# A change to a kernel

A Trainium2 kernel in raw Bass. Each change is traced through the code before it is run; then its result is given, and at the end why.

## The inputs

From the reference program:

~~~python
D_MODEL = 2048
BATCH = 1
SEQ = 256
DEPTH = 1
MIX_WIDTH = D_MODEL
DIFF_WIDTH = MIX_WIDTH // 2
MLA_WIDTH = MIX_WIDTH - DIFF_WIDTH
DIFF_HEAD_DIM = 64
DIFF_V_DIM = 2 * DIFF_HEAD_DIM
DIFF_HEADS = DIFF_WIDTH // DIFF_V_DIM
DIFF_ROT_DIM = DIFF_HEAD_DIM // 4
ROPE_THETA = 500000.0
LAMBDA_INIT_STD = 0.1
MLA_V_DIM = 128
MLA_HEADS = MLA_WIDTH // MLA_V_DIM
MLA_NOPE_DIM = 128
MLA_ROPE_DIM = 64
MLA_ROPE_THETA = 10000.0
Q_LORA_RANK = D_MODEL // 4
KV_LORA_RANK = D_MODEL // 8
D_FF = 4 * D_MODEL
Q_BLOCK = 128
NORM_EPS = 1e-6
N_MOD = 6
DIFF_Q_COLS = DIFF_HEADS * 2 * DIFF_HEAD_DIM
DIFF_K_COLS = DIFF_HEADS * 2 * DIFF_HEAD_DIM
DIFF_V_COLS = DIFF_HEADS * DIFF_V_DIM
IN_COLS = DIFF_Q_COLS + DIFF_K_COLS + DIFF_V_COLS + Q_LORA_RANK + KV_LORA_RANK + MLA_ROPE_DIM
HEAD_DIM = 128
MOBA_HEADS = 8
MOBA_BLOCK = 256
MOBA_TOPK = 3
DSA_HEADS = 8
IDX_HEADS = 16
IDX_DIM = 64
DSA_TOPK_MAX = 256
D_FF_2 = 4 * D_MODEL
ROPE_THETA_2 = 10000.0
Q_CHUNK = 32
RMS_EPS = 1e-6
def setup_inputs(seed=0):
    out = dict(first_inputs(seed))
    for name, value in second_inputs(seed + 1).items():
        if name != "x":
            out[name + "_2"] = value
    return out
def setup_inputs(seed=0):
    import zlib
    import numpy as np
    out = dict(_drawn_inputs(seed))
    spreads = {}
    factors = {'g_norm_mix': 5.476,
     'lambda_q1': 3.966,
     'lambda_k1': 5.527,
     'lambda_q2': 8.0,
     'lambda_k2': 8.0,
     'g_diff_sub': 4.765,
     'g_q_a': 8.0,
     'g_kv_a': 6.742,
     'g_norm_ffn': 2.827,
     'g_pre_mix_2': 2.905,
     'g_post_mix_2': 16.339,
     'g_pre_ffn_2': 49.662,
     'g_post_ffn_2': 89.151}
    for name, (base, spread) in spreads.items():
        noise = np.random.default_rng([zlib.crc32(name.encode()), seed]).standard_normal(out[name].shape)
        drawn = base * np.exp(spread * noise) if base else spread * noise
        out[name] = __import__('jax').numpy.asarray(drawn.astype(out[name].dtype))
    for name, factor in factors.items():
        out[name] = (out[name] * factor).astype(out[name].dtype)
    return out
~~~

## The kernel

This version passes the check below. Parts that the changes do not touch are left out, as marked.

~~~python
from contextlib import ExitStack
import numpy as np
import concourse.bass as bass
from concourse import mybir
ALU = mybir.AluOpType
ACT = mybir.ActivationFunctionType
AX = mybir.AxisListType
F32 = mybir.dt.float32
F32R = mybir.dt.float32r
I32 = mybir.dt.int32
P = 128
D = 2048
S = 256
# ... lines 14 to 31 left out
NC = 512
CHUNK = CK * NC
# ... lines 34 to 51 left out
def constants():
# ... lines 53 to 74 left out
    parts = [("ident", np.eye(P)), ("ones", np.ones((P, P))), ("turn64", turn(64, 32)),
# ... lines 76 to 83 left out
    return np.ascontiguousarray(np.concatenate([m for _, m in parts], 1).astype(np.float32)), at
# ... lines 85 to 97 left out
def build(nc, A, out, at):
# ... lines 99 to 108 left out
    with ctx:
# ... lines 110 to 121 left out
        consts = sb("consts_sb", [P, at["inv_d"][1]])
# ... lines 123 to 137 left out
        ps = ctx.enter_context(nc.psum_tensor("ps", [P, 8, 512], F32))
        def const(name):
            a, b = at[name]
            return consts[:, a:b]
        ident, ones = const("ident"), const("ones")
# ... lines 143 to 150 left out
        mod_rows = work[:, 2, NC:2 * NC]
# ... lines 152 to 182 left out
        ada_used, acc_cleared, seg_reduced, mod_ready = (sem(n) for n in ("ada_used", "acc_cleared", "seg_reduced", "mod_ready"))
# ... lines 184 to 258 left out
        norm_at = {name: i for i, (name, _) in enumerate(NORMS)}
        block = ctx.enter_context(nc.Block())
        @block.sync
        def _(sp):
            def load(dst, src):
                sp.dma_start(dst, src).then_inc(consts_landed, 16)
            load(consts[:, :], A["consts"])
# ... lines 266 to 313 left out
            def slot(n, width=NC):
                return raw[n % RAW][:, 0:CK * width].rearrange("p (t n) -> p t n", n=width)
            def groups(n0, d, w, col, per, t0=0):
                for u in range(2):
                    for c in range(per):
                        n = n0 + u * per + c
                        chunk(n, d, (slot(n), w[:, bass.ds(t0 + CK * c, CK), bass.ds(col + u * NC, NC)]))
            def loop(phase, w, col, pairs, per=FULL):
                n0 = first[phase][0]
                with sp.Fori(0, pairs) as i:
                    groups(n0, i * (2 * per), w, i * (2 * NC) + col, per)
            w = tiled["w_in"]
            for pair in range(2):
                groups(2 * FULL * pair, 0, w, 2 * pair * NC, FULL)
            groups(first["v1"][0], 0, w, 4 * NC, FULL)
            for c in range(FULL):
                n = first["qlat"][0] + c
                chunk(n, 0, (slot(n), w[:, CK * c:CK * c + CK, 6 * NC:7 * NC]))
            for c in range(FULL):
                n = first["kvlat"][0] + c
                rows = w[:, CK * c:CK * c + CK, 7 * NC:7 * NC + 320]
# ... lines 335 to 343 left out
            for c in range(4):
                n = first["kvb"][0] + c
                chunk(n, 0, (slot(n), tiled["w_kv_b"][:, :, c * NC:(c + 1) * NC]))
            for p, (g, q, c) in enumerate(OUT1):
                n = first["out1"][0] + p
                chunk(n, 0, (slot(n), tiled["w_out"][:, CK * c:CK * c + CK, q * NC:(q + 1) * NC]))
                if 2 <= p < 2 * KT - 4:
                    scale_half(p + 4)
            def feed_forward(phase, w1, w2):
                n0 = first[phase][0]
                with sp.Fori(0, QUARTERS) as q:
                    with sp.Fori(0, 2) as i:
                        groups(n0, q * (8 * FULL) + i * (2 * FULL), w1, q * D + i * (2 * NC), FULL)
                    with sp.Fori(0, 2) as i:
                        groups(n0 + 4 * FULL, q * (8 * FULL) + i * (2 * FULL), w2, i * (2 * NC), FULL, q * KT)
# ... lines 359 to 361 left out
            groups(first["v2a"][0], 0, w, 4 * NC, FULL)
            groups(first["qi2"][0], 0, w, 12 * NC, FULL)
            for c in range(FULL):
                n = first["ki2"][0] + c
                rows = w[:, CK * c:CK * c + CK, 14 * NC:14 * NC + 80]
                chunk(n, 0, (slot(n, 144)[:, :, IDX_DIM:144], rows), (slot(n, 144)[:, :, 0:IDX_DIM], rows[:, :, 0:IDX_DIM]))
            loop("qk2b", w, 6 * NC, 2)
            groups(first["v2b"][0], 0, w, 10 * NC, FULL)
            loop("gates", w, 14 * NC + 80, 4)
# ... lines 371 to 374 left out
            for q in range(4):
                sp.wait_ge(y_copied, QT * (q + 1))
                sp.dma_start(out[0][:, q * NC:(q + 1) * NC].rearrange("(t p) n -> p t n", p=P), out_tok[:, :, q * NC:(q + 1) * NC])\
# ... lines 378 to 381 left out
        def _(pool):
# ... lines 383 to 437 left out
        def _(act):
# ... lines 439 to 481 left out
            def warm_root():
                nc.scalar.activation(work[:, 6, 1000:1002], ones[:, 0:2], ACT.Sqrt)
# ... lines 484 to 534 left out
            act.wait_ge(mod_ready, 2)
# ... lines 536 to 644 left out
            act.wait_ge(mod_ready, 5)
# ... lines 646 to 664 left out
            act.wait_ge(mod_ready, 8)
# ... lines 666 to 698 left out
            act.wait_ge(mod_ready, 11)
# ... lines 700 to 707 left out
        def _(dve):
# ... lines 709 to 732 left out
            def finish_row(seg):
                dve.wait_ge(seg_reduced, seg + 1)
                b = VEC["b_ada"] + seg * KT
                V.tensor_tensor(mods[:, seg * KT:(seg + 1) * KT].rearrange("p (j c) -> p j c", c=4),
                                ps[:, 7, :].rearrange("p (c j n) -> p n j c", c=4, j=4)[:, 0],
                                vecs[:, b:b + KT].rearrange("p (j c) -> p j c", c=4), ALU.add).then_inc(mod_ready, 1)
            def finish(seg):
                dve.wait_ge(seg_reduced, seg + 1)
                b = VEC["b_ada"] + seg * KT
                V.tensor_tensor(mods[:, seg * KT:(seg + 1) * KT], ps[:, 5 + seg % 3, 0:KT], vecs[:, b:b + KT], ALU.add).then_inc(mod_ready, 1)
# ... lines 743 to 809 left out
            def root(name, bank=4):
                dve.wait_ge(sum_spread, norm_at[name] + 1)
                inverse_root(ps[:, bank, 0:S], 1.0 / (norm_tiles[name] * P), rstd, rstd2, root_tmp)
# ... lines 813 to 862 left out
            def rope(x, cos, sin, bank=4):
                k, n = ropes[0], x.shape[1]
                ropes[0] += 1
                rot = ps[:, bank:bank + (n + 1) // 2, :].rearrange("p b (j n) -> p (b j) n", n=S)[:, 0:n, :]
# ... lines 867 to 914 left out
            dve.wait_ge(mod_ready, 2)
# ... lines 916 to 952 left out
            group(n0, g0, out=values(vtok(DV)[:, :, 0:NC]), after=diff_step(0, {1: rope_keys(0), 3: rope_keys(1)}))
            group(n0 + FULL, g0 + 1, out=values(vtok(DV)[:, :, NC:2 * NC]), after=diff_step(1, {3: lambda: finish_row(2)}))
# ... lines 955 to 1082 left out
            def third_sum():
                add_squares("ffn", 2)
                dve.wait_ge(mod_ready, 5)
# ... lines 1086 to 1101 left out
            dve.wait_ge(mod_ready, 5)
# ... lines 1103 to 1131 left out
            dve.wait_ge(mod_ready, 8)
# ... lines 1133 to 1174 left out
            def rotated_groups(phase, phase_v, q0, v0, m0, start=None, batches=lambda g: {}, after={}):
# ... lines 1176 to 1180 left out
                for u in range(2):
                    group(n0 + FULL * u, g0 + u, out=values(vtok(v0)[:, :, u * NC:(u + 1) * NC]), batches=batches(4 + u),
# ... lines 1183 to 1240 left out
            def post(name, bank, k):
# ... lines 1242 to 1245 left out
                for q in range(4):
                    tile = slice(4 * q, 4 * q + 4)
                    link(V.tensor_tensor(y[:, tile, :], y[:, tile, :], spread(ps[:, bank, 0:S], 4), ALU.mult))
# ... lines 1249 to 1256 left out
            dve.wait_ge(mod_ready, 11)
# ... lines 1258 to 1271 left out
            def last_segment():
                finish(11)
                dve.wait_ge(mod_ready, 12)
# ... lines 1275 to 1281 left out
        def _(pe):
            M = nc.tensor.matmul
# ... lines 1284 to 1286 left out
            def product(h, l, right, out, start, stop):
                M(out, h, right[:, 0:S], start=start, stop=False)
                M(out, h, right[:, S:2 * S], start=False, stop=False)
                return M(out, l, right[:, 0:S], start=False, stop=stop)
            def group(n, g, per=FULL, d=0, dg=0, src=acts, tile0=0, width=NC, places=(0, 1, 2, 3), fresh=None, middle=None, batches={},
# ... lines 1292 to 1318 left out
            def value_product(out, k, hw, lw, start, stop):
                for t in range(QT):
                    xh, xl = acts[:, k, t * P:(t + 1) * P], acts[:, k, S + t * P:S + (t + 1) * P]
                    M(out(t), xh, hw, start=start, stop=False)
                    M(out(t), xh, lw, start=False, stop=False)
                    last = M(out(t), xl, hw, start=False, stop=stop)
                return last
            def value_group(n, g, middle=None, batches={}, pairs=False, after={}):
                free(g)
                for c in range(FULL):
                    slot = (n + c) % SPLIT
                    pe.wait_ge(lo_ready, n + c + 1)
                    h = hi[slot][:, :].rearrange("p (t n) -> p t n", n=NC)
                    l = lo[slot][:, :].rearrange("p (t n) -> p t n", n=NC)
# ... lines 1333 to 1350 left out
            def turn(matrix, x, g, bank=4):
# ... lines 1352 to 1356 left out
                for b in range(0, n, 2):
                    m = min(2, n - b)
                    last = M(ps[:, bank + b // 2, 0:m * S], const(matrix), x[:, b:b + m, :], start=True, stop=True)
                last.then_inc(turned, 1)
            def reduce_segment(seg, acc):
                pe.wait_ge(ada_used, ADA * KT * (seg + 1))
                if seg >= 3:
                    pe.wait_ge(mod_ready, seg - 2)
                for t in range(KT):
                    last = M(ps[:, 5 + seg % 3, t:t + 1], ada_acc(acc)[:, t * P:(t + 1) * P], ones[:, 0:1], start=True, stop=True)
                last.then_inc(seg_reduced, 1)
            def spread_sum(name, bank=4):
# ... lines 1369 to 1374 left out
                for j in range(tiles):
                    last = M(ps[:, bank, 0:S], ones, sq_sum[:, j, :], start=j == 0, stop=j == tiles - 1)
# ... lines 1377 to 1379 left out
            for k, rows in enumerate(VEC_ROWS):
                m = sum(r for _, r in rows)
# ... lines 1382 to 1385 left out
            M(ps[:, 1, 0:S], ones[0:1, :], pos_f, start=True, stop=True).then_inc(pos_spread, 1)
            pe.wait_ge(lam_row, 1)
            M(ps[:, 2, 0:1], ones[0:1, :], lam_work[0:1, 133:134], start=True, stop=True).then_inc(lam_spread, 1)
# ... lines 1389 to 1399 left out
            for s in range(2):
                for k in range(KT):
                    n = KT * s + k
                    pe.wait_ge(start_landed[n % START], 16 * (n // START + 1))
                    for j in range(4):
                        last = M(ps[32 * j:32 * j + 32, 5 + s, :], silu_wide[:, k, :], start_ring[n % START][:, j * NC:(j + 1) * NC],
# ... lines 1406 to 1409 left out
            def turn_rows(seg):
                pe.wait_ge(rows_copied, seg + 1)
                if seg:
                    pe.wait_ge(mod_ready, seg)
# ... lines 1414 to 1416 left out
            def pair(p):
# ... lines 1418 to 1421 left out
                for j in range(4):
                    last = M(ps[32 * j:32 * j + 32, 6, :], silu_wide[:, k, :],
                             pair_tiles[p % 2][j // 2][:, (j % 2) * NC:(j % 2 + 1) * NC], start=k == 0, stop=k == KT - 1)
# ... lines 1425 to 1430 left out
            def diff_scores(i, t):
# ... lines 1432 to 1437 left out
                for j in range(4):
                    r, tile = slice(DIFF_DH * (j % 2), DIFF_DH * (j % 2 + 1)), 2 * i + j // 2
                    last = M(ps[:, 4 + j % 2, (j // 2) * S:(j // 2 + 1) * S], proj[r, DQ + tile, t * P:(t + 1) * P], proj[r, DK + tile, :],
# ... lines 1441 to 1448 left out
            def diff_values(i):
                pe.wait_ge(pT_ready, 2 * i + 2)
                pe.wait_ge(group_out, first["v1"][1] + 1 + i // 2)
                for j in range(2):
                    for kt in range(QT):
                        last = M(ps[:, 7, j * S:(j + 1) * S], vtok(DV)[:, kt, (2 * i + j) * P:(2 * i + j + 1) * P], diff_pT[:, kt, j, :],
# ... lines 1455 to 1484 left out
            value_group(n0 + FULL, g0 + 1, pairs=True, after=diff_step(1, {2: rows_2}, (mod_ready, 3)))
# ... lines 1486 to 1493 left out
            def head_sums():
                for h in range(2):
                    pe.wait_ge(dn_sq, h + 1)
                    for c in range(HEADS * QT // 2):
                        at = h * HEADS * QT // 2 + c
                        last = M(ps[:, 4, at:at + 1], work[:, h, c * P:(c + 1) * P], ones[:, 0:1], start=True, stop=True)
# ... lines 1500 to 1503 left out
            def head_spread():
                pe.wait_ge(mod_ready, 4)
                pe.wait_ge(roped, 6)
                for h in range(2):
                    pe.wait_ge(dn_diagonal, h + 1)
                    for b in range(2):
                        last = M(ps[:, 4 + 2 * h + b, :], ones, work[:, 2 + h, b * 512:(b + 1) * 512], start=True, stop=True)
# ... lines 1511 to 1518 left out
            for c in range(4):
# ... lines 1520 to 1528 left out
                for q in range(QT):
                    o = out[:, 2 + q, :].rearrange("p (h n) -> p h n", n=P)
                    for t in range(2):
                        xh, xl = acts[:, 12 + t, q * P:(q + 1) * P], acts[:, 12 + t, S + q * P:S + (q + 1) * P]
                        M(o, xh, h[:, t, :, 1, :], start=t == 0, stop=False)
                        M(o, xh, l[:, t, :, 1, :], start=False, stop=False)
                        last = M(o, xl, h[:, t, :, 1, :], start=False, stop=t == 1)
# ... lines 1536 to 1540 left out
            def mla_scores(i, t):
                b = mla_banks(i, t)
                for j in range(4):
                    o = b[:, j % 2, (j // 2) * S:(j // 2 + 1) * S]
                    r = slice(MLA_ROPE * (j % 2), MLA_ROPE * (j % 2 + 1))
                    M(o, proj[:, QN + 4 * i + j, t * P:(t + 1) * P], proj[:, KN + 4 * i + j, :], start=True, stop=False)
                    last = M(o, proj[r, QR + 2 * i + j // 2, t * P:(t + 1) * P], proj[r, KPE, :], start=False, stop=True)
# ... lines 1548 to 1555 left out
            def mla_values(i):
                pe.wait_ge(pT_ready, MLA0 + 2 * i + 2)
                o = mla_out(i)
                for j in range(4):
                    for kt in range(QT):
                        last = M(o[:, j, :], vtok(VM)[:, kt, (4 * i + j) * P:(4 * i + j + 1) * P], pT[:, kt, j, :],
                                 start=kt == 0, stop=kt == QT - 1)
                last.then_inc(pv_done, 1)
            def second_scores():
                mla_values(0)
                pe.wait_ge(group_out, first["out1"][1])
                mla_scores(1, 0)
            def second_tokens():
                pe.wait_ge(o_split, 2)
                mla_scores(1, 1)
            pe.wait_ge(roped, 7)
            pe.wait_ge(group_out, first["kvb"][1] + 2)
            pe.wait_ge(dn_normed, 2)
            mla_scores(0, 0)
            mla_scores(0, 1)
            hooks = {28: lambda: reduce_segment(4, 0), 3: lambda: mla_turn(0, 0), 4: lambda: mla_turn(0, 1), 6: second_scores, 9: second_tokens, 10: lambda: mla_turn(1, 0),
                     12: lambda: mla_turn(1, 1), 13: lambda: mla_values(1)}
            n0, g0 = first["out1"]
            split_ready = {0: 1, 16: 2, 18: 3}
            for p, (g, q, c) in enumerate(OUT1):
                if p == out1_first[g]:
                    free(g0 + g)
                if p in split_ready:
                    pe.wait_ge(o_split, split_ready[p])
                pe.wait_ge(lo_ready, n0 + p + 1)
                slot = (n0 + p) % SPLIT
                h = hi[slot][:, :].rearrange("p (t n) -> p t n", n=NC)
                l = lo[slot][:, :].rearrange("p (t n) -> p t n", n=NC)
                out = out_banks(g0 + g)
                for t in range(CK):
                    k = CK * c + t
                    for j in range(4):
                        js = slice(j * P, (j + 1) * P)
                        last = product(h[:, t, js], l[:, t, js], acts[:, k, :], out[:, j, :], p == out1_first[g] and t == 0 and j % 2 == 0,
                                       p == out1_last[g] and t == CK - 1 and j % 2 == 1)
                last.then_inc(weights_used, 1)
                if p in hooks:
                    hooks[p]()
            def step_scores(i, t):
                if i == 0:
                    pe.wait_ge(x_updated, 4)
                    pe.wait_ge(shift_roped, 8 + 2 + 1)
                    pe.wait_ge(ix_relu, BATCHES)
                    if t:
                        pe.wait_ge(mod_ready, 10)
                elif t:
                    pe.wait_ge(o_stored, 4 + i)
                b = step_banks(i, t)
                for j in range(4):
                    last = M(b[:, j % 2, (j // 2) * S:(j // 2 + 1) * S], proj[:, QUERY[i] + j, t * P:(t + 1) * P], proj[:, KEYS[i] + j, :],
                             start=True, stop=True)
                last.then_inc(scored, 1)
            def step_turn(i, t):
                pe.wait_ge(probs_ready, 2 * (STEP0 + i) + t + 1)
                b = step_banks(i, t)
                for kt in range(QT):
                    for j in range(4):
                        last = nc.tensor.transpose(b[:, kt, j * P:(j + 1) * P], scores[t][:, PLACE[j], kt * P:(kt + 1) * P], ident)
                last.then_inc(p_turned, 1)
            def step_values(i):
                pe.wait_ge(pT_ready, 2 * (STEP0 + i) + 2)
                pe.wait_ge(group_out, first["gates"][1])
                o, v = step_out(i), vtok((MV, SV)[i // 2])
                for j in range(4):
                    for kt in range(QT):
                        h = 4 * (i % 2) + j
                        last = M(o[:, j, :], v[:, kt, h * P:(h + 1) * P], pT[:, kt, j, :], start=kt == 0, stop=kt == QT - 1)
                last.then_inc(pv_done, 1)
            def step_hooks(i):
                def at_0():
                    if i == 0:
                        reduce_segment(9, 1)
                    step_scores(i, 0)
                return [{0: at_0, 2: lambda: step_scores(i, 1), 7: lambda: step_turn(i, 0)},
                        {0: lambda: step_turn(i, 1), 3: lambda: step_values(i)}]
            def stats(buf, begin, end, width=1, tile0=0):
                for j in range(4):
                    for t in range(QT):
                        right = ones[:, 0:1] if width == 1 else pair_cols[:, tile0 + j, :]
# ... lines 1640 to 1645 stand in the diff
                pe.wait_ge(sq_ready, piece0[name] + 4)
                stats(sq_piece[1], False, True).then_inc(stat_ready, 1)
            def piece_stats(name, q, width=1):
                pe.wait_ge(sq_ready, piece0[name] + q + 1)
                stats(stat_piece[q], q == 0, q == 3, width, 4 * q).then_inc(stat_read, 1)
            spreads = [0]
            def spread_root(out):
# ... lines 1653 to 1660 stand in the diff
                        group(n0 + FULL * u, g0 + u, FULL, dq * (8 * FULL) + i * (2 * FULL), dq * 8 + i * 2, fresh=fresh if u == 0 else None)
                with pe.Fori(0, 2) as i:
                    for u in range(2):
                        group(n0 + (4 + u) * FULL, g0 + 4 + u, FULL, dq * (8 * FULL) + i * (2 * FULL), dq * 8 + i * 2, src=f_acts,
                              fresh={KT - 4: (group_out, dq * 8 + (g0 + 4))} if u == 0 else None)
            def feed_forward(phase, name, after):
                n0, g0 = first[phase]
                with pe.Fori(0, QUARTERS - 1) as q:
                    quarter(n0, g0, q, normed_pieces(name))
                if phase == "ff1":
                    for seg in (5, 6, 7):
                        reduce_segment(seg, seg - 5)
                e = QUARTERS - 1
                n0, g0 = n0 + 8 * FULL * e, g0 + 8 * e
                with pe.Fori(0, 2) as i:
                    for u in range(2):
                        group(n0 + FULL * u, g0 + u, FULL, i * (2 * FULL), i * 2)
# ... lines 1678 to 1686 stand in the diff
                    pe.wait_ge(wi_copied, 1)
                else:
                    pe.wait_ge(ix_relu, b)
                for j in range(4):
                    h = h0 + j
                    r = slice(IDX_DIM * (h % 2), IDX_DIM * (h % 2 + 1))
                    last = M(ps[:, 6 + j % 2, (j // 2) * S:(j // 2 + 1) * S], proj[r, QI + h // 2, t * P:(t + 1) * P], tables[r, 3, :],
                             start=True, stop=True)
                last.then_inc(ix_scored, 1)
            def rotated_groups(phase, phase_v, q0, fresh=None, start=None, batches=lambda g: {}, after={}):
                n0, g0 = first[phase]
                for g in range(4):
                    group(n0 + FULL * g, g0 + g, fresh=fresh if g == 0 else None, batches=batches(g), after=after if g == 0 else {},
                          middle=None if g else start)
                n1, g1 = first[phase_v]
                for u in range(2):
                    value_group(n1 + FULL * u, g1 + u, batches=batches(4 + u))
            rotated_groups("qk2a", "v2a", MQ, normed_pieces("premix"), after={2: lambda: reduce_segment(8, 0)})
            n0, g0 = first["qi2"]
            for u in range(2):
                group(n0 + FULL * u, g0 + u)
            n0, g0 = first["ki2"]
            group(n0, g0, width=P + IDX_HEADS, places=(0, 2))
            def start_index():
                pe.wait_ge(group_out, first["ki2"][1] + 1)
                for t in range(QT):
                    last = nc.tensor.transpose(ps[:, 6, t * IDX_HEADS:(t + 1) * IDX_HEADS], tables[0:IDX_HEADS, 2, t * P:(t + 1) * P],
                                               ident[0:IDX_HEADS, 0:IDX_HEADS])
                last.then_inc(wi_turned, 1)
            rotated_groups("qk2b", "v2b", SQ, None, start_index, index_batches)
            n0, g0 = first["gates"]
            for g in range(2 * STEPS):
                group(n0 + g * FULL, g0 + g, after=step_hooks(g // 2)[g % 2])
# ... lines 1720 to 1734 stand in the diff
                    for j in range(4):
                        last = nc.tensor.transpose(ps[:, 4 * t + q, j * P:(j + 1) * P], xT[:, 4 * q + j, t * P:(t + 1) * P], ident)
                    last.then_inc(y_turned, 1)
_INS = ["x", "c", "positions", "w_ada", "b_ada", "g_norm_mix", "w_in", "lambda_q1", "lambda_k1", "lambda_q2", "lambda_k2",
        "g_diff_sub", "g_q_a", "w_q_b", "g_kv_a", "w_kv_b", "w_out", "g_norm_ffn", "w_ff1", "w_ff2", "g_final", "c_2",
        "w_ada_2", "b_ada_2", "g_pre_mix_2", "g_post_mix_2", "w_in_2", "w_moba_out_2", "w_dsa_out_2", "w_o_2",
        "g_pre_ffn_2", "g_post_ffn_2", "w_ff1_2", "w_ff2_2"]
def kernel(**inputs):
    import concourse.bacc as bacc
    from concourse.bass_utils import run_bass_kernel_spmd
    nc = bacc.Bacc("TRN2", target_bir_lowering=False, num_devices=1)
    arrays, aps = {}, {}
    table, at = constants()
    given = {name: np.ascontiguousarray(inputs[name]) for name in _INS}
    given["consts"] = table
    for name, a in given.items():
        arrays[f"in_{name}"] = a
        aps[name] = nc.dram_tensor(f"in_{name}", a.shape, mybir.dt.from_np(a.dtype), kind="ExternalInput").ap()
    out = nc.dram_tensor("out", (1, S, D), F32, kind="ExternalOutput").ap()
    build(nc, aps, out, at)
    r = run_bass_kernel_spmd(nc, [arrays], core_ids=[0])
    return r.results[0]["out"]
~~~

## The check

Each version is built for the chip and then run in the instruction-level simulator with its race detector on. The run must end, and the outputs must be finite and agree with the reference within bounds. A version can fail by a data race, a semaphore race, a deadlock, NaN or inf, wrong values, a read of memory that it has not written, or a refusal by the build. The simulator fills memory that was never written with NaN and refuses most reads of bytes that still belong to an earlier tile.

## Change 1, to the kernel above

~~~diff
--- before.py
+++ after.py
@@ -1640,6 +1640,9 @@
                         last = M(ps[:, 4, t * width:(t + 1) * width], buf[:, j, t * P:(t + 1) * P], right,
                                  start=begin and j == 0 and t == 0, stop=end and j == 3 and t == QT - 1)
                 return last
+            def stay_warm(bank, n):
+                for _ in range(n):
+                    M(ps[:, bank, :], ones, consts[:, 0:NC], start=True, stop=True)
             def added_stats(name):
                 pe.wait_ge(sq_added, adds0[name] + 2)
                 stats(sq_sum, True, False)
@@ -1653,8 +1656,11 @@
                 spreads[0] += 1
                 pe.wait_ge(rs_diagonal, spreads[0])
                 M(out, ones, diagonal.rearrange("p t n -> p (t n)"), start=True, stop=True).then_inc(rs_spread, 1)
+            stay_warm(6, 2)
             added_stats("ffn")
+            stay_warm(6, 1)
             spread_root(ps[:, 5, 0:S])
+            stay_warm(6, 3)
             def quarter(n0, g0, dq, fresh=None, last=False):
                 with pe.Fori(0, 2) as i:
                     for u in range(2):
@@ -1678,9 +1684,12 @@
                 for q in range(4):
                     group(n0 + (4 + q) * FULL, g0 + 4 + q, src=f_acts, fresh={KT - 4: (group_out, g0 + 4)} if q == 0 else None, after=after(q))
             feed_forward("ff1", "ffn", lambda q: {4: lambda: piece_stats("final", q - 1, 2)} if q else {})
+            stay_warm(6, 4)
             piece_stats("final", 3, 2)
+            stay_warm(6, 3)
             spread_root(ps[:, 5, 0:S])
             spread_root(ps[:, 4, 0:S])
+            stay_warm(6, 1)
             def index_batch(b):
                 t, h0 = b // 4, 4 * (b % 4)
                 if b == 0:
@@ -1720,15 +1729,24 @@
             loop("moba", 2, HALF, fresh={0: (o_split, 4), 4: (o_split, 5)})
             loop("dsa", 2, HALF, 8, fresh={0: (o_split, 6), 4: (o_split, 7)})
             loop("o2", 2, fresh={4 * q: (o_split, 8 + q) for q in range(4)})
+            stay_warm(7, 4)
             added_stats("post")
+            stay_warm(7, 1)
             spread_root(ps[:, 5, 0:S])
             reduce_segment(10, 2)
             for q in range(4):
                 piece_stats("preffn", q)
+                if q < 3:
+                    stay_warm(7, 1)
+            stay_warm(7, 1)
             spread_root(ps[:, 5, S:2 * S])
+            stay_warm(7, 3)
             feed_forward("ff2", "preffn", lambda q: {} if q else {3: lambda: reduce_segment(11, 0)})
+            stay_warm(6, 2)
             added_stats("postffn")
+            stay_warm(6, 1)
             spread_root(ps[:, 7, 0:S])
+            stay_warm(6, 2)
             for q in range(4):
                 pe.wait_ge(x_updated, 8 + q + 1)
                 for t in range(QT):
~~~

### Trace

1. The hunks, in order.
- Hunk 1 adds `stay_warm(bank, n)`. It issues n matmuls into the whole of `ps[:, bank, :]`, with `ones` stationary, `consts[:, 0:NC]` moving, `start=True, stop=True`, no wait and no increment.
- Hunk 2, after the out1 loop: bank 6 twice before `added_stats("ffn")`, once before `spread_root(ps[:, 5, 0:S])`, three times after it.
- Hunk 3, after `feed_forward("ff1", ...)`: bank 6, four, three and one time around `piece_stats` and the two spreads.
- Hunk 4, after o2: bank 7 around the post and preffn statistics. After ff2: bank 6 twice, once and twice.

2. Operands. `ones` is 128 by 128 fp32. `consts[:, 0:NC]` is 512 columns, and the output is 512 fp32 words, exactly one 2 KiB bank. `ps` is `[P, 8, 512]`, so indices 6 and 7 exist. The whole of `consts` arrives in one DMA, `load(consts[:, :], A["consts"])`, and earlier matmuls already use `ones` and `ident` from it. The end of the table (`at["inv_d"][1]`) is on an unprinted line, but four 128-column parts reach 512, and three are printed before further ones. Legality closes here.

3. Do the new matmuls break an accumulation? `added_stats` runs its statistics group over bank 4, and `piece_stats` keeps one open in bank 4 across q = 0..3. `spread_root` writes banks 5, 4 or 7. Each `stay_warm` has `first_mm` in bank 6 or 7. The zero region is that one bank, so bank 4's bits survive. The single `stay_warm(7, 1)` calls between the preffn pieces are harmless to the sum.

4. Who else uses bank 6? `reduce_segment` writes `ps[:, 5 + seg % 3, t:t + 1]`: segments 4, 7 and 10 give bank 6; 5, 8 and 11 give bank 7; 3, 6 and 9 give bank 5. VectorE consumes this in `finish`: it waits `seg_reduced, seg + 1`, reads `ps[:, 5 + seg % 3, 0:KT]`, then increments `mod_ready`. Release of a segment's bank is therefore `mod_ready >= seg + 1`. The passing code guards reuse with `if seg >= 3: pe.wait_ge(mod_ready, seg - 2)`: segment 7 waits for 5, which is the completion of `finish(4)`.

5. First place, before `added_stats("ffn")`. The hooks hold `28: lambda: reduce_segment(4, 0)`, and segment 4 lands in bank 6 columns 0..15. OUT1 has 32 entries, so p = 29, 30 and 31 follow. Then `stay_warm(6, 2)` overwrites all 512 columns. Is a `mod_ready >= 5` wait met on PE in between?

6. The PE waits after the hook at p = 28 to the end are `pe.wait_ge(lo_ready, n0 + p + 1)`, plus `free` when a group begins. `split_ready` only has 0, 16 and 18. None names `mod_ready`. The last earlier PE wait on it inside `reduce_segment(4, 0)` is for 2, which covers segment 1. `added_stats` waits `sq_added`, but only after the first two new matmuls have been issued.

7. Could `lo_ready` carry the order? It would if the engine that splits weights ran `finish(4)` before the split of chunk 31. The place of the `finish(4)` call, the value of `SPLIT` and the splitting loop are left out. What is visible points both ways: `third_sum` holds `dve.wait_ge(mod_ready, 5)`, so `finish(4)` precedes it on VectorE, yet splitting runs ahead of PE through a ring (`slot = (n0 + p) % SPLIT`), so chunk 31 may already be split while PE is at 28. No printed line orders the VectorE read before the overwrite.

8. Consequence. TensorE writes bank 6 over all four quadrants while `finish(4)` may be reading the same words. The Trainium skill on PSUM says hardware does not arbitrate: a TensorE write and a VectorE access to one bank and quadrant at once raise `PSUM_COLLISION`. If the write comes first, the read instead takes sums of constants as modulation values. Both are an unordered write against a read.

9. Was the old code safe without that wait? Yes. After out1 it wrote only banks 4 and 5 here, and bank 6 next by `reduce_segment(7, ...)`, which waits `mod_ready >= 5`. Thus the new matmuls are the first unguarded reuse.

10. Second place, `stay_warm(6, 4)` after ff1. Segment 7 was put in bank 6 before the last quarter. PE then runs eight groups with `free` and `group_out` waits. Ordering after `finish(7)` is likely if VectorE runs it before that quarter's evacuations, but the call is unprinted. No `mod_ready >= 8` wait is printed on PE, so this stays a smaller, open risk.

11. Bank 7 after o2. Segment 8 was consumed before `pe.wait_ge(mod_ready, 10)` in `step_scores(0, 1)`. The attention outputs are covered by the `o_split` waits 4 to 11 in moba, dsa and o2. `reduce_segment(11, 0)` follows on PE, in order.

12. Bank 6 after ff2. Segment 10 was written before the preffn pieces. ScalarE has `act.wait_ge(mod_ready, 11)`; if it precedes the normed pieces that ff2 consumes, `finish(10)` has ended. The final transposes reuse bank 6 on the same engine, and matmuls complete in program order.

13. Deadlock and semaphore faults: nothing added waits or increments, so every count stays as it was.

14. Ranking. The first fault met is the pair `reduce_segment(4, 0)` to `finish(4)` against `stay_warm(6, 2)`: bank 6 is overwritten three chunks later with no `mod_ready` wait. Its only possible cover is the unprinted place of `finish(4)` relative to the last splits. The segment 7 case comes second. The forecast is a reported race on PSUM bank 6.

Verdict before the run: it fails with a data race (chance of passing: 27 in 100).

### Result

The version failed with a data race.

~~~text
PsumBankConflict: PSUM bank conflict (core 0): PE WRITE(ps) and the earlier DVE READ(ps) both use PSUM bank 6, partitions 0-31, and nothing orders them: the earlier instruction is DVE instruction #400 and engine PE is only synchronized with DVE instructions through #393.
Prior Instruction I-5638 : DVE TensorTensor wait:S[seg_reduced]>=5 out=[dt.float32@mods_set+64:[[192, 128], [1, 16]]] in=[dt.float32@ps_set+3072:[[4096, 128], [1, 16]], dt.float32@vecs_set+215:[[343, 128], [1, 16]]] op=AluOpType.add  update:S[mod_ready]++1
Current Instruction I-11543 :  PE Matmult out=[dt.float32@ps_set+3072:[[4096, 128], [1, 512]]] in=[dt.float32@consts_sb_set:[[2050, 128], [1, 512]], dt.float32@consts_sb_set+128:[[2050, 128], [1, 128]]] start_tensor_calc=True stop_tensor_calc=True tile_size=(128, 128) tile_position=(0, 0) 
~~~

## Trying a fix

Steps 5 to 8 found it: DVE #400 is `finish(4)` reading bank 6 (`seg_reduced` 5), and I-11543 is `stay_warm(6, 2)`, with PE synchronized only through #393. PE needs `mod_ready` 5 there, and 8 before `stay_warm(6, 4)` for step 10's segment 7.

~~~diff
--- before.py
+++ after.py
@@ -1657,4 +1657,5 @@
                 pe.wait_ge(rs_diagonal, spreads[0])
                 M(out, ones, diagonal.rearrange("p t n -> p (t n)"), start=True, stop=True).then_inc(rs_spread, 1)
+            pe.wait_ge(mod_ready, 5)
             stay_warm(6, 2)
             added_stats("ffn")
@@ -1685,4 +1686,5 @@
                     group(n0 + (4 + q) * FULL, g0 + 4 + q, src=f_acts, fresh={KT - 4: (group_out, g0 + 4)} if q == 0 else None, after=after(q))
             feed_forward("ff1", "ffn", lambda q: {4: lambda: piece_stats("final", q - 1, 2)} if q else {})
+            pe.wait_ge(mod_ready, 8)
             stay_warm(6, 4)
             piece_stats("final", 3, 2)
~~~

Each wait puts the VectorE read of bank 6 before TensorE's overwrite. Segments 4 and 7 are already reduced when PE reaches them, and the next `mod_ready` increments need later reductions on PE, so the counts hold. The risk is a deadlock if the left-out `finish(7)` follows a VectorE wait for the last `final` statistics; it likely comes earlier, with the gate of segment 5. A hidden conflict in bank 7 after o2 is the other risk. Chance of passing: 83 in 100.

The patched version passed the check.

The run confirms that nothing the check tests is left unordered, and that neither wait deadlocks; the patched version was not run on a chip. The patch cures the fault and keeps every filler; PE now waits for `finish(4)` and `finish(7)`. No run had the wait for 5 alone, so it is not shown that PE needs the wait for 8, and the forecast guessed where the left-out `finish(7)` stands. After ff2, a wait for 11 would state segment 10's release explicitly.

## Why change 1 failed

The deciding rule is the checker's: accesses by two engines to one bank and the same 32-partition quadrant must be ordered. In this code the order is the `mod_ready` release of the bank. Before the change, the guard inside `reduce_segment` protected the reuse; `stay_warm` skips it. On a chip the outcome depends on timing: the Trainium skill's PSUM page says that colliding reads mostly get wrong data, and an earlier write would replace the sums.

The trace in hindsight. Steps 5 and 6 decided it: the hook at 28, then no `mod_ready` wait. Step 7 left open whether `lo_ready` carries the order, on unprinted splitting lines; the message settles that it does not.

Step 10 says "No `mod_ready >= 8` wait is printed on PE". Printed ones exist later: `reduce_segment(10, 2)` waits 10 - 2 = 8, and `step_scores` waits 10. Before that place the strongest printed PE wait on `mod_ready` is 5, so its doubt stands. The patched version puts `pe.wait_ge(mod_ready, 8)` there, so it lacks that risk.

Step 9's claim about banks until segment 7 rests partly on left-out `group` lines; the `o_split` cover in step 11 and the ScalarE order in step 12 rest on other left-out lines. The patched version passed with no new wait at those two places.

To carry over. When matmuls are added that write any part of a PSUM bank, find the earlier VectorE and ScalarE accesses to that bank in the same quadrants, and require that PE be ordered after each before the new write: by a wait for that access's own increment, or for one that is ordered after it. A wait on another stream counts only if its increment is ordered after the access; here `lo_ready` did not give that order. Later accesses by those engines must in turn be ordered after the new matmuls.
